# A change to a kernel

A Trainium2 kernel in Tile. Each change is traced through the code before it is run; then its result is given, and at the end why.

## The inputs

From the reference program:

~~~python
D_MODEL = 1024
BATCH = 1
SEQ = 512
DEPTH = 2
CHUNK = 64
HEAD_DIM = 64
RET_HEADS = 6
SB_HEADS = 6
GLA_HEADS = 4
RET_W = RET_HEADS * HEAD_DIM
SB_W = SB_HEADS * HEAD_DIM
GLA_W = GLA_HEADS * HEAD_DIM
GLA_GATE_RANK = 16
GLA_TAU = 16.0
D_FF = 2816
FFN_CONV = 3
SB_BLOCK = 128
ROPE_BASE = 10000.0
EPS = 1e-6
IN_COLS = 4 * RET_W + 3 * SB_W + 4 * GLA_W + GLA_GATE_RANK
kernel_name = "hybrid_retention_stickbreak_gla_convffn"
_drawn_inputs = setup_inputs
def setup_inputs(seed: int = 0) -> dict:
    key = jax.random.key(seed)
    ks = jax.random.split(key, 20)
    f32 = jnp.float32
    nrm = lambda k, shape, sc: jax.random.normal(k, shape, f32) * sc
    L, D = DEPTH, D_MODEL
    return {
        "x": nrm(ks[0], (BATCH, SEQ, D), 1.0),
        "c": nrm(ks[1], (BATCH, D), 1.0),
        "ada_w": nrm(ks[2], (L, D, 6 * D), 0.5 * D ** -0.5),
        "ada_b": nrm(ks[3], (L, 6 * D), 0.02),
        "pre_mix_g": 1.0 + nrm(ks[4], (L, D), 0.05),
        "post_mix_g": 1.0 + nrm(ks[5], (L, D), 0.05),
        "w_in": nrm(ks[6], (L, D, IN_COLS), D ** -0.5),
        "gla_w2": nrm(ks[7], (L, GLA_GATE_RANK, GLA_W), GLA_GATE_RANK ** -0.5),
        "gla_b": nrm(ks[8], (L, GLA_W), 0.1),
        "ret_norm_g": 1.0 + nrm(ks[9], (L, RET_W), 0.05),
        "gla_norm_g": 1.0 + nrm(ks[10], (L, GLA_W), 0.05),
        "w_out": nrm(ks[11], (L, D, D), D ** -0.5),
        "pre_ffn_g": 1.0 + nrm(ks[12], (L, D), 0.05),
        "post_ffn_g": 1.0 + nrm(ks[13], (L, D), 0.05),
        "w_up": nrm(ks[14], (L, D, 2 * D_FF), D ** -0.5),
        "conv_w": nrm(ks[15], (L, FFN_CONV, D_FF), FFN_CONV ** -0.5),
        "conv_b": nrm(ks[16], (L, D_FF), 0.02),
        "w_down": nrm(ks[17], (L, D_FF, D), D_FF ** -0.5),
    }
def setup_inputs(seed=0):
    import zlib
    import numpy as np
    out = dict(_drawn_inputs(seed))
    spreads = {}
    factors = {'gla_b': 6.36,
     'ret_norm_g': 4.789,
     'gla_norm_g': 5.187,
     'post_ffn_g': 2.82,
     'conv_b': 7.504}
    for name, (base, spread) in spreads.items():
        noise = np.random.default_rng([zlib.crc32(name.encode()), seed]).standard_normal(out[name].shape)
        drawn = base * np.exp(spread * noise) if base else spread * noise
        out[name] = __import__('jax').numpy.asarray(drawn.astype(out[name].dtype))
    for name, factor in factors.items():
        out[name] = (out[name] * factor).astype(out[name].dtype)
    return out
~~~

## The kernel

This version passes the check below. Parts that the changes do not touch are left out, as marked.

~~~python
import math
from contextlib import ExitStack
import numpy as np
import concourse.bass as bass
import concourse.tile as tile
from concourse import mybir
from concourse._compat import with_exitstack
F32 = mybir.dt.float32
F32R = mybir.dt.float32r
BF16 = mybir.dt.bfloat16
U32 = mybir.dt.uint32
AF = mybir.ActivationFunctionType
ALU = mybir.AluOpType
AX = mybir.AxisListType
P = 128
S = 512
D = 1024
KT = D // P
L = 2
FF = 2816
NF = FF // P
CH = 64
NCH = S // CH
NTB = S // P
RH, SH, GH = 6, 6, 4
EPS = 1e-6
TAU = 16.0
LEVELS = (64, 32, 16, 8, 4, 2)
TCOLS = (
    [("sq", j, 1536 + P * j) for j in range(3)]
    + [("sk", j, 1920 + P * j) for j in range(3)]
    + [("gq", j, 2688 + P * j) for j in range(2)]
    + [("gk", j, 2944 + P * j) for j in range(2)]
    + [("rq", j, P * j) for j in range(3)]
    + [("rk", j, 384 + P * j) for j in range(3)]
    + [("rg", j, 1152 + P * j) for j in range(3)]
    + [("gg", j, 3456 + P * j) for j in range(2)]
)
TIDX = {(n, j): i for i, (n, j, _) in enumerate(TCOLS)}
KPERM = (3, 4, 5, 6, 7, 0, 1, 2)
PV = {}
for _n, _w in (("pm", 8), ("pf", 8), ("sh1", 8), ("sc1", 8), ("sh2", 8), ("sc2", 8), ("cw", 3 * NF), ("cb", NF),
               ("rn", 3), ("gn", 2), ("gb", 2)):
    PV[_n] = sum(w for _, w in PV.values()), _w
NPV = sum(w for _, w in PV.values())
PV = {k: v[0] for k, v in PV.items()}
ADA_G = {"sh1": (0, 1), "sc1": (2, 3), "g1": (4, 5), "sh2": (6, 7), "sc2": (8, 9), "g2": (10, 11)}
@with_exitstack
# ... lines 49 to 58 stand in the diff
    po = ctx.enter_context(tc.tile_pool(name="po", bufs=1, space=bass.MemoryType.PSUM))
    pg = ctx.enter_context(tc.tile_pool(name="pg", bufs=1, space=bass.MemoryType.PSUM))
    cnt = [0]
# ... lines 62 to 69 stand in the diff
        return pj.tile([P, 512], F32, tag="pj", name=nm("pj"))
    def psz():
        return pz.tile([P, 512], F32, tag="pz", name=nm("pz"))
    def pso():
        return po.tile([P, 512], F32, tag="po", name=nm("po"))
# ... lines 75 to 82 stand in the diff
    def as32(t):
        return t.bitcast(F32)
    def const(name, shape, dt=F32):
        t = cp.tile(list(shape), dt, tag=name, name=name)
        ld(t, A[name])
        return t
    cT = const("cT", (P, KT))
    pv = [None, None]
    pv[0] = cp.tile([P, NPV], F32, tag="pv0", name="pv0")
    ld(pv[0], A["pv"][0])
    ident = const("ident", (P, P))
    ones = cp.tile([P, P], F32, tag="ones", name="ones")
    V.memset(ones, 1.0)
    onec = ones[:, 0:1]
    nhalf = cp.tile([P, 1], F32, tag="nhalf", name="nhalf")
# ... lines 98 to 126 stand in the diff
                modT[l, which] = cp.tile([P, KT], F32, tag=f"mod{l}{which}", name=f"mod{l}{which}")
            for j in range(4):
                PE.matmul(ps2[:, j : j + 1], R[:, j * P : (j + 1) * P], onec, start=True, stop=True)
            o = PV[which] + 4 * half
# ... lines 131 to 142 stand in the diff
    def make_A(l, n):
        a = cp.tile([P, KT], F32, tag=f"A{l}{n}", name=f"A{l}{n}")
        o = PV["pm" if n == 1 else "pf"]
        V.scalar_tensor_tensor(a, modT[l, f"sc{n}"], 1.0, pv[l][:, o : o + 8], ALU.add, ALU.mult)
        return a
    def rstd_of(parts):
        v = small(1)
        if len(parts) == 1:
            V.tensor_scalar(v, parts[0], 1.0 / D, EPS, ALU.mult, ALU.add)
        else:
            V.tensor_tensor(v, parts[0], parts[1], ALU.add)
            V.tensor_scalar(v, v, 1.0 / D, EPS, ALU.mult, ALU.add)
# ... lines 155 to 182 stand in the diff
        V.tensor_tensor(l_, raw, as32(h), ALU.subtract)
        return h, l_
    def mm3(o, lh, ll, rh, rl, start, stop, **k):
# ... lines 186 to 193 stand in the diff
    REG = ((0, 0, 512), (1, 0, 384), (2, 0, 256), (1, 384, 128))
    WID = (512, 512, 256)
    def scores(par, qh, ql, kh, kl):
        ps = [psz() for _ in range(3)]
        rows = slice(64 * par, 64 * par + 64)
        for i, (b, o, w) in enumerate(REG):
            ks, qs = slice(i * P, i * P + P), slice(i * P, S)
            first = i < 3
            mm3(ps[b][:, o : o + w], kh[rows, ks], kl[rows, ks], qh[rows, qs], ql[rows, qs], first, True,
                skip_group_check=True)
        return ps
    def weigh(at, v, oc):
        o = pso()
        for i, (b, off, w) in enumerate(REG):
            for par in range(2):
                PE.matmul(o[64 * par : 64 * par + 64, i * P : S], v[i][:, oc + 64 * par : oc + 64 * par + 64],
# ... lines 210 to 222 stand in the diff
        V.tensor_tensor(y, y, t, ALU.mult)
        return y
    def gated(o, gcol, gate):
        y = head_rstd(o)
        V.scalar_tensor_tensor(y, o, gcol, y, ALU.mult, ALU.mult)
        V.tensor_tensor(y, y, gate, ALU.mult)
        return split(y)
# ... lines 230 to 247 stand in the diff
    pend = []
# ... lines 249 to 292 stand in the diff
        def tile_T(n, j):
# ... lines 294 to 349 stand in the diff
                    for cpar in range(2):
                        c = 2 * tb + cpar
                        V.tensor_copy(
                            vbd[pr][c // 4][64 * h : 64 * h + 64, c % 4, 64 * h : 64 * h + 64],
# ... lines 354 to 403 stand in the diff
                    rows = slice(64 * h, 64 * h + 64)
                    for u in range(2):
                        us = slice(4 * u, 4 * u + 4)
                        if E3 is None:
                            V.tensor_copy(kbd[u][rows, :, rows], k3[rows, us, :])
                        else:
                            V.tensor_tensor(kbd[u][rows, :, rows], k3[rows, us, :], E3[rows, us, :], ALU.mult)
                ps = psz()
                for c in range(NCH):
                    cs = slice(c * CH, c * CH + CH)
                    PE.matmul(ps[:, cs], kbd[c // 4][:, c % 4, :], qt[:, cs], start=True, stop=True)
                p3 = ps.rearrange("p (c t) -> p c t", t=CH)
                if m is None:
                    SC.copy(sc, p3)
                else:
# ... lines 419 to 441 stand in the diff
                PE.matmul(pk[c % 2][:, (c // 2) * P : (c // 2) * P + P], kdT[rows, c // 2, :],
                          vtok[c // 2][rows, j * P : j * P + P], start=True, stop=True)
            for c in range(NCH - 1):
                for h in range(2):
                    rows = slice(64 * h, 64 * h + 64)
                    src = pk[c % 2][rows, (c // 2) * P + 64 * h : (c // 2) * P + 64 * h + 64]
                    dst = st[c // 4][rows, c % 4, rows]
                    if c == 0:
                        V.tensor_copy(dst, src)
                    else:
                        V.scalar_tensor_tensor(dst, st[(c - 1) // 4][rows, (c - 1) % 4, rows], dl[rows, c : c + 1],
                                               src, ALU.mult, ALU.add)
            o = pso()
            for c in range(NCH):
                cs = slice(c * CH, c * CH + CH)
# ... lines 457 to 481 stand in the diff
            V.tensor_tensor(a, a, cos, ALU.mult)
# ... lines 483 to 516 stand in the diff
            wh, wl = unit(A["wo"][l, 0, u], (P, 2, 512))
            for kk in range(2):
                k = KPERM[2 * u + kk]
                for tb in range(NTB):
                    cs = slice(tb * P, tb * P + P)
                    mm3(acc[tb], mh[k][:, cs], ml[k][:, cs], wh[:, kk, :], wl[:, kk, :], u + kk == 0, 2 * u + kk == 7)
        first = [close0(acc[tb], Gt[l, "g1"]) for tb in range(NTB)]
        ws = [unit(A["wo"][l, 1, u], (P, 2, 512)) for u in range(4)]
        for tb in range(NTB):
            cs = slice(tb * P, tb * P + P)
            ps = psz()
            for i in range(KT):
# ... lines 529 to 545 stand in the diff
            cw = [pvl[:, PV["cw"] + NF * i + j : PV["cw"] + NF * i + j + 1] for i in range(3)]
# ... lines 547 to 559 stand in the diff
            def step(w, u, tb):
                cs = slice(tb * P, tb * P + P)
                for kk in range(2):
                    k = 2 * u + kk
                    mm3(acc[tb], gh[k][:, cs], gl[k][:, cs], w[0][:, kk, :], w[1][:, kk, :], k == 0, k == NF - 1)
            late = 8 if half else 10
            for u in range(late):
                w = unit(A["wd"][l, half, u], (P, 2, 512))
                for tb in range(NTB):
                    step(w, u, tb)
            ws = [unit(A["wd"][l, half, u], (P, 2, 512)) for u in range(late, 11)]
            for tb in range(NTB):
# ... lines 572 to 623 stand in the diff
    i = np.arange(P)
    c["tri"] = np.where(i[:, None] >= i[None, :], -1.0, 0.0).astype(f)
    c["negones"] = np.full((P, P), -1.0, f)
    c["negm"] = np.where(i[:, None] >= i[None, :], -1e30, 0.0).astype(f)
    c["blk64"] = np.where(i[:, None] // 64 == i[None, :] // 64, 1.0 / 64, 0.0).astype(f)
    r = np.ones((P, S), f)
    r[:, ::CH] = 0.0
    c["reset"] = r
    s, t = np.arange(P)[:, None] % CH, np.arange(CH)[None, :]
    c["lev"] = np.ascontiguousarray(
        np.stack([(s // m == t // m) & (s // (m // 2) != t // (m // 2)) for m in LEVELS], 1)).astype(np.uint32)
    half = 32
    freqs = (f(10000.0) ** (-np.arange(half, dtype=f) / f(half))).astype(f)
    ang = (np.arange(S, dtype=f)[None, :] * freqs[:, None]).astype(f)
    cos, sin = np.cos(ang).astype(f), np.sin(ang).astype(f)
    c["cos"] = np.tile(cos, (4, 1))
    c["sin"] = np.concatenate([-sin, sin, -sin, sin], 0)
    lg = np.log1p(-(2.0 ** (-5.0 - np.arange(RH))))
    s, t = np.arange(P)[:, None], np.arange(S)[None, :]
    rel = np.where(s // CH == t // CH, np.abs(t - s), t - s)
    c["decay"] = np.stack([np.where(t // CH >= s // CH, np.exp(g * np.maximum(rel, 0)) * 0.125, 0.0) for g in lg]).astype(f)
    return c
def layout(i):
    i = {k: np.asarray(v) for k, v in i.items()}
    o = {"x": np.ascontiguousarray(i["x"][0]), "cT": np.ascontiguousarray(i["c"][0].reshape(KT, P).T)}
    c = np.ascontiguousarray
    def per(v):
        return v.reshape(L, -1, P).transpose(0, 2, 1)
    ab = i["ada_b"].reshape(L, 6, D)
    o["pv"] = c(np.concatenate(
        [per(i["pre_mix_g"]), per(i["pre_ffn_g"]), per(ab[:, 0]), per(ab[:, 1]), per(ab[:, 3]), per(ab[:, 4])]
        + [per(i["conv_w"][:, n]) for n in range(3)]
        + [per(i["conv_b"]), per(i["ret_norm_g"]), per(i["gla_norm_g"]), per(i["gla_b"])], 2))
    o["gbias"] = c(ab[:, [2, 5]])
    o["gpost"] = c(np.stack([i["post_mix_g"], i["post_ffn_g"]], 1))
    o["gla_w2"] = c(i["gla_w2"])
    o["ada"] = c(i["ada_w"].reshape(L, 4, 2, P, 12, 512).transpose(0, 4, 1, 3, 2, 5))
    w = i["w_in"]
    o["wT"] = c(np.stack([w[:, :, a : a + P].reshape(L, KT, P, P).transpose(0, 2, 1, 3).reshape(L, P, KT * P)
                          for _, _, a in TCOLS], 1))
# ... lines 664 to 676 left out
def kernel(**inputs):
# ... lines 678 to 681 left out
    A = {n: nc.dram_tensor(n, a.shape, mybir.dt.from_np(a.dtype), kind="ExternalInput").ap() for n, a in arrays.items()}
# ... lines 683 to 687 left out
~~~

## The check

Each version is built for the chip and then run in the instruction-level simulator with its race detector on. The run must end, and the outputs must be finite and agree with the reference within bounds. A version can fail by a data race, a semaphore race, a deadlock, NaN or inf, wrong values, a read of memory that it has not written, or a refusal by the build. The simulator fills memory that was never written with NaN and refuses most reads of bytes that still belong to an earlier tile. Tile gives a tile its slot at its first write; tiles of one tag take their slots in the order in which the code first writes them, while other ready work may be reordered; a deadlock over slots is found when the kernel is built.

## Change 1, to the kernel above

~~~diff
--- before.py
+++ after.py
@@ -49,10 +49,14 @@
 def trunk(ctx: ExitStack, tc: tile.TileContext, A, out, dbg=None):
     nc = tc.nc
     cp = ctx.enter_context(tc.tile_pool(name="cp", bufs=1))
-    tp = ctx.enter_context(tc.tile_pool(name="tp", bufs=58))
+    tiles = {t: ctx.enter_context(tc.tile_pool(name=f"t{t}", bufs=n))
+             for t, n in (("m", 22), ("gl", 14), ("ge", 4), ("gv", 8), ("hl", 6))}
     rp = ctx.enter_context(tc.tile_pool(name="rp", bufs=3))
+    ap_ = ctx.enter_context(tc.tile_pool(name="ap_", bufs=3))
     hp = ctx.enter_context(tc.tile_pool(name="hp", bufs=4))
     lp = ctx.enter_context(tc.tile_pool(name="lp", bufs=4))
+    dp = ctx.enter_context(tc.tile_pool(name="dp", bufs=1, space=bass.MemoryType.DRAM))
+    hnp = ctx.enter_context(tc.tile_pool(name="hnp", bufs=1))
     sp = ctx.enter_context(tc.tile_pool(name="sp", bufs=16))
     pj = ctx.enter_context(tc.tile_pool(name="pj", bufs=2, space=bass.MemoryType.PSUM))
     pz = ctx.enter_context(tc.tile_pool(name="pz", bufs=4, space=bass.MemoryType.PSUM))
@@ -62,8 +66,8 @@
     def nm(s):
         cnt[0] += 1
         return f"{s}_{cnt[0]}"
-    def T(shape=(P, 512), dt=F32):
-        return tp.tile(list(shape), dt, tag="t", name=nm("t"))
+    def T(tag="m", shape=(P, 512), dt=F32):
+        return tiles[tag].tile(list(shape), dt, tag=tag, name=nm(tag + "_"))
     def small(n):
         return sp.tile([P, 8], F32, tag="s", name=nm("s"))[:, :n]
     def psj():
@@ -75,8 +79,12 @@
     def psg():
         return pg.tile([P, 512], F32, tag="pg", name=nm("pg"))
     V, SC, G, PE = nc.vector, nc.scalar, nc.gpsimd, nc.tensor
-    def ld(t, src):
-        nc.sync.dma_start(t, src)
+    lastw = [None]
+    def ld(t, src, gated=False):
+        if gated:
+            with tc.issue_after(lastw[0].ins):
+                return nc.sync.dma_start(t, src)
+        return nc.sync.dma_start(t, src)
     def tap(name, ap):
         if dbg is not None and name in dbg:
             ld(dbg[name], ap)
@@ -98,29 +106,48 @@
     V.memset(nhalf, -0.5)
     epsc = cp.tile([P, 1], F32, tag="epsc", name="epsc")
     V.memset(epsc, EPS)
-    x = [cp.tile([P, D], F32, tag=f"x{tb}", name=f"x{tb}") for tb in range(NTB)]
+    xs = [A["x"][tb * P : tb * P + P, :] for tb in range(NTB)]
     csil = cp.tile([P, KT, 32], F32, tag="csil", name="csil")
     G.memset(csil, 0.0)
-    SC.activation(csil[:, :, 0], cT, AF.Silu)
+    last = SC.activation(csil[:, :, 0], cT, AF.Silu)
+    tables = [None]
+    def act_tables(after):
+        with tc.issue_after(after.ins):
+            tables[0] = SC.preload_act_table_set("natural_log_exp_and_others")
+    last_act = [None]
+    def act(*a, **k):
+        with tc.issue_after(tables[0].ins):
+            last_act[0] = SC.activation(*a, **k)
+    act_tables(last)
+    last = None
+    junk = cp.tile([P, 512], BF16, tag="junk", name="junk")
     modT = {}
     Gt = {}
-    def ada_mm(l, g):
+    def ada_pe(l, g, tags):
         ps = psg()
-        for u in range(4):
-            raw = rp.tile([P, 2, 512], F32, tag="raw", name=nm("raw"))
-            ld(raw, A["ada"][l, g, u])
-            for kk in range(2):
-                k = 2 * u + kk
-                q = k % 4
-                PE.matmul(ps[32 * q : 32 * q + 32, :], csil[:, k, :], raw[:, kk, :], start=(k < 4), stop=(k >= 4),
-                          tile_position=(0, 32 * q))
-        return ps
-    def ada(l, g):
+        for k in range(KT):
+            raw = T(tags[k])
+            ld(raw, A["ada"][l, g, k // 2, :, k % 2, :])
+            q = k % 4
+            PE.matmul(ps[32 * q : 32 * q + 32, :], csil[:, k, :], raw, start=(k < 4), stop=(k >= 4),
+                      tile_position=(0, 32 * q))
+        R = T()
+        SC.copy(R, ps)
+        return R
+    def ada_dve(l, g):
+        R = T("hl")
+        for k in range(KT):
+            raw = ap_.tile([P, 512], F32, tag="ada", name=nm("ada"))
+            lastw[0] = ld(raw, A["ada"][l, g, k // 2, :, k % 2, :])
+            if k == 0:
+                V.tensor_scalar(R, raw, csil[:, k, 0:1], None, ALU.mult)
+            else:
+                V.scalar_tensor_tensor(R, raw, csil[:, k, 0:1], R, ALU.mult, ALU.add)
+        return R
+    def ada(l, g, tags=None):
         which = [n for n, gs in ADA_G.items() if g in gs][0]
         half = ADA_G[which].index(g)
-        ps = ada_mm(l, g)
-        R = T()
-        SC.copy(R, ps)
+        R = ada_dve(l, g) if tags is None else ada_pe(l, g, tags)
         ps2 = psg()
         if which[0] == "s":
             if (l, which) not in modT:
@@ -131,12 +158,12 @@
             V.tensor_tensor(modT[l, which][:, 4 * half : 4 * half + 4], ps2[:, 0:4], pv[l][:, o : o + 4], ALU.add)
         else:
             if (l, which) not in Gt:
-                Gt[l, which] = cp.tile([P, D], F32, tag=which, name=f"{which}_{l}")
-            bb, pg_ = T(), T()
+                Gt[l, which] = cp.tile([P, D], F32, tag="gate", name=f"{which}_{l}")
+            bb, pg_ = T("hl"), T("hl")
             cs = slice(half * 512, half * 512 + 512)
             n = 0 if which == "g1" else 1
-            ld(bb, A["gbias"][l, n, cs].partition_broadcast(P))
-            ld(pg_, A["gpost"][l, n, cs].partition_broadcast(P))
+            ld(bb, A["gbias"][l, n, cs].partition_broadcast(P), True)
+            ld(pg_, A["gpost"][l, n, cs].partition_broadcast(P), True)
             PE.matmul(ps2, ones, R, start=True, stop=True)
             V.tensor_tensor(bb, ps2, bb, ALU.add)
             V.tensor_tensor(Gt[l, which][:, cs], bb, pg_, ALU.mult)
@@ -155,28 +182,35 @@
         r = small(1)
         G.tensor_tensor(r, v, nhalf, ALU.pow)
         return r
-    def prenorm(tb, a, sh, hi, lo):
-        junk = T((P, D), BF16)
-        ss = small(1)
-        SC.activation(junk, x[tb], AF.Square, accum_out=ss)
-        r = rstd_of([ss])
+    def load_x(tb):
+        xt = [T("gv"), T("gv")]
+        for h in range(2):
+            ld(xt[h], xs[tb][:, h * 512 : h * 512 + 512], lastw[0] is not None)
+        return xt
+    def square_sums(xt):
+        ss = [small(1), small(1)]
+        for h in range(2):
+            SC.activation(junk, xt[h], AF.Square, accum_out=ss[h])
+        return ss
+    def prenorm(tb, xt, a, sh, hi, lo):
+        r = rstd_of(square_sums(xt))
         cs = slice(tb * P, tb * P + P)
         for h in range(2):
-            xn = T()
-            V.tensor_scalar(xn, x[tb][:, h * 512 : h * 512 + 512], r, None, ALU.mult)
+            xn = T("hl")
+            V.tensor_scalar(xn, xt[h], r, None, ALU.mult)
             ps = psj()
             for j in range(4):
                 PE.transpose(ps[:, j * P : j * P + P], xn[:, j * P : j * P + P], ident)
-            f = T()
+            f = T("hl", (P, 4, P))
             for j in range(4):
                 k = 4 * h + j
-                js = slice(j * P, j * P + P)
-                SC.activation(hi[k][:, cs], ps[:, js], AF.Identity, bias=sh[:, k : k + 1], scale=a[:, k : k + 1])
-                V.tensor_scalar(f[:, js], ps[:, js], a[:, k : k + 1], sh[:, k : k + 1], ALU.mult, ALU.add)
-                V.tensor_tensor(lo[k][:, cs], f[:, js], as32(hi[k][:, cs]), ALU.subtract)
+                V.tensor_scalar(f[:, j, :], ps[:, j * P : j * P + P], a[:, k : k + 1], sh[:, k : k + 1], ALU.mult, ALU.add)
+            ks = slice(4 * h, 4 * h + 4)
+            SC.copy(hi[:, tb, ks, :], f)
+            V.tensor_tensor(lo[:, tb, ks, :], f, as32(hi[:, tb, ks, :]), ALU.subtract)
     def unit(src, shape=(P, 1024)):
         raw = rp.tile(list(shape), F32, tag="raw", name=nm("raw"))
-        ld(raw, src)
+        lastw[0] = ld(raw, src)
         h = hp.tile(list(shape), F32R, tag="hi", name=nm("hi"))
         l_ = lp.tile(list(shape), F32R, tag="lo", name=nm("lo"))
         SC.copy(h, raw)
@@ -186,8 +220,8 @@
         PE.matmul(o, lh, rh, start=start, stop=False, **k)
         PE.matmul(o, lh, rl, start=False, stop=False, **k)
         PE.matmul(o, ll, rh, start=False, stop=stop, **k)
-    def split(ps):
-        h, l_ = T(dt=F32R), T(dt=F32R)
+    def split(ps, th="m", tl="m"):
+        h, l_ = T(th, dt=F32R), T(tl, dt=F32R)
         SC.copy(h, ps)
         V.tensor_tensor(l_, ps, as32(h), ALU.subtract)
         return h, l_
@@ -210,13 +244,13 @@
                           at[par][b][:, off : off + w], start=(i == 0), stop=(i == 3), skip_group_check=True)
         return o
     def head_rstd(o):
-        sq = T()
+        sq = T("hl")
         SC.activation(sq, o, AF.Square)
         ps = psz()
         PE.matmul(ps, C["blk64"], sq, start=True, stop=True)
-        y, t = T(), T()
-        SC.activation(y, ps, AF.Ln, bias=epsc, scale=1.0)
-        SC.activation(y, y, AF.Exp, scale=-0.5)
+        y, t = T("hl"), T("hl")
+        act(y, ps, AF.Ln, bias=epsc, scale=1.0)
+        act(y, y, AF.Exp, scale=-0.5)
         V.tensor_tensor(t, y, y, ALU.mult)
         V.scalar_tensor_tensor(t, ps, EPS, t, ALU.add, ALU.mult)
         V.tensor_scalar(t, t, -0.5, 1.5, ALU.mult, ALU.add)
@@ -230,18 +264,17 @@
     C = {}
     def late_consts():
         for n in ("tri", "negones"):
-            t = T((P, P))
+            t = T("hl", (P, P))
             ld(t, A[n])
             C[n] = cp.tile([P, P], F32R, tag=n, name=n)
             V.tensor_copy(C[n], t)
-        t = T((P, P))
+        t = T("hl", (P, P))
         ld(t, A["negm"])
         C["negm"] = cp.tile([P, P], BF16, tag="negm", name="negmb")
         V.tensor_copy(C["negm"], t)
         C["identb"] = cp.tile([P, P], BF16, tag="identb", name="identb")
         V.tensor_copy(C["identb"], ident)
         C["blk64"] = const("blk64", (P, P))
-        C["reset"] = const("reset", (P, S))
         C["lev"] = const("lev", (P, len(LEVELS), CH), U32)
         pv[1] = cp.tile([P, NPV], F32, tag="pv1", name="pv1")
         ld(pv[1], A["pv"][1])
@@ -249,44 +282,63 @@
     def fill():
         if pend:
             ada(*pend.pop(0))
-    def proj_T(w, hnh, hnl, ps=None, cols=slice(0, S)):
+    def proj_T(w, hnh, hnl, ps=None, blocks=slice(0, NTB)):
         ps = psj() if ps is None else ps
         wh, wl = w
+        o = ps.rearrange("p (b t) -> p b t", t=P)[:, blocks, :]
         for k in range(KT):
             ks = slice(k * P, k * P + P)
-            mm3(ps[:, cols], wh[:, ks], wl[:, ks], hnh[k][:, cols], hnl[k][:, cols], k == 0, k == KT - 1)
+            mm3(o, wh[:, ks], wl[:, ks], hnh[:, blocks, k, :], hnl[:, blocks, k, :], k == 0, k == KT - 1)
         return ps
-    def proj_tok(src, n, hnh, hnl, use):
+    def proj_tok(src, n, hnh, hnl, use, halves=False):
         ws = []
         for u in range(4):
             h, l_ = unit(src[u], (P, 2, n))
             ws.append((h, l_))
+        if halves:
+            acc = [psz() for _ in range(NTB)]
+            for half in range(2):
+                for tb in range(NTB):
+                    cs = slice(tb * P, tb * P + P)
+                    for k in range(4 * half, 4 * half + 4):
+                        wh, wl = ws[k // 2]
+                        mm3(acc[tb][:, :n], hnh[:, tb, k, :], hnl[:, tb, k, :], wh[:, k % 2, :], wl[:, k % 2, :], k == 0,
+                            k == KT - 1)
+                    if half:
+                        use(tb, acc[tb])
+            return
         for tb in range(NTB):
             cs = slice(tb * P, tb * P + P)
             ps = psj()
             for k in range(KT):
                 wh, wl = ws[k // 2]
-                mm3(ps[:, :n], hnh[k][:, cs], hnl[k][:, cs], wh[:, k % 2, :], wl[:, k % 2, :], k == 0, k == KT - 1)
+                mm3(ps[:, :n], hnh[:, tb, k, :], hnl[:, tb, k, :], wh[:, k % 2, :], wl[:, k % 2, :], k == 0, k == KT - 1)
             use(tb, ps)
     def close0(ps, g):
-        junk = T((P, 512), BF16)
         ss = small(1)
         SC.activation(junk, ps, AF.Square, accum_out=ss)
         y = T()
         V.tensor_tensor(y, ps, g[:, 0:512], ALU.mult)
         return ss, y
-    def close1(tb, ps, g, first):
+    def close1(tb, ps, g, first, last=False):
         ss0, y0 = first
-        junk = T((P, 512), BF16)
         ss = small(1)
         SC.activation(junk, ps, AF.Square, accum_out=ss)
-        y = T()
+        y = T("ge")
         V.tensor_tensor(y, ps, g[:, 512:1024], ALU.mult)
         r = rstd_of([ss0, ss])
-        V.scalar_tensor_tensor(x[tb][:, 0:512], y0, r, x[tb][:, 0:512], ALU.mult, ALU.add)
-        V.scalar_tensor_tensor(x[tb][:, 512:1024], y, r, x[tb][:, 512:1024], ALU.mult, ALU.add)
+        xt = load_x(tb)
+        for h, yh in enumerate((y0, y)):
+            V.scalar_tensor_tensor(xt[h], yh, r, xt[h], ALU.mult, ALU.add)
+        dst = out[tb * P : tb * P + P, :]
+        if not last:
+            dst = dp.tile([P, D], F32, tag=f"x{tb}", name=nm(f"x{tb}"))
+            xs[tb] = dst
+        for h in range(2):
+            ld(dst[:, h * 512 : h * 512 + 512], xt[h])
+        return xt
     def new_hn():
-        return [T(dt=F32R) for _ in range(KT)], [T(dt=F32R) for _ in range(KT)]
+        return [hnp.tile([P, NTB, KT, P], F32R, tag=t, name=nm(t)) for t in ("hnh", "hnl")]
     def mixer(l, hnh, hnl, after):
         pvl = pv[l]
         mh, ml = [None] * KT, [None] * KT
@@ -294,56 +346,16 @@
             return proj_T(unit(A["wT"][l, TIDX[n, j]]), hnh, hnl)
         sv, rv = [None] * NTB, [None] * NTB
         def use_sv(tb, ps):
-            sv[tb] = T((P, 384))
+            sv[tb] = T("m", (P, 384))
             SC.copy(sv[tb], ps[:, 0:384])
-        proj_tok(A["wsv"][l], 384, hnh, hnl, use_sv)
-        def sb_head(par, qh, ql, kh, kl):
-            ps = scores(par, qh, ql, kh, kl)
-            Lh, Ll, at = [None] * 3, [None] * 3, [None] * 3
-            for i, (b, o, w) in enumerate(REG):
-                PE.matmul(ps[b][:, o : o + P], C["identb"], C["negm"], start=False, stop=True, skip_group_check=True)
-            for b in (2, 1, 0):
-                w = WID[b]
-                z = ps[b][:, :w]
-                e = T()
-                SC.activation(e[:, :w], z, AF.Abs)
-                SC.activation(e[:, :w], e[:, :w], AF.Exp, scale=-1.0)
-                SC.activation(e[:, :w], e[:, :w], AF.Ln, bias=onec, scale=1.0)
-                V.scalar_tensor_tensor(e[:, :w], z, 0.0, e[:, :w], ALU.max, ALU.add)
-                Lh[b], Ll[b] = T(dt=F32R), T(dt=F32R)
-                SC.copy(Lh[b][:, :w], e[:, :w])
-                V.tensor_tensor(Ll[b][:, :w], e[:, :w], as32(Lh[b][:, :w]), ALU.subtract)
-                at[b] = e
-            for i in (3, 2, 1, 0):
-                b, o, w = REG[i]
-                for i2 in range(i, 4):
-                    b2, o2, w2 = REG[i2]
-                    m = C["tri"] if i2 == i else C["negones"]
-                    d = (i2 - i) * P
-                    for X in (Lh, Ll):
-                        PE.matmul(ps[b][:, o + d : o + w], m, X[b2][:, o2 : o2 + w2], start=False, stop=True,
-                                  skip_group_check=True)
-            for b in (2, 1, 0):
-                SC.activation(at[b][:, : WID[b]], ps[b][:, : WID[b]], AF.Exp)
-            return at
-        for j in range(3):
-            ps = tile_T("sq", j)
-            qh, ql = T(dt=F32R), T(dt=F32R)
-            SC.activation(qh, ps, AF.Copy, scale=0.125)
-            V.scalar_tensor_tensor(ql, ps, 0.125, as32(qh), ALU.mult, ALU.subtract)
-            kh, kl = split(tile_T("sk", j))
-            fill()
-            at = [sb_head(par, qh, ql, kh, kl) for par in range(2)]
-            o = weigh(at, sv, P * j)
-            mh[3 + j], ml[3 + j] = split(o)
-            tap(f"sb{l}{j}", as32(mh[3 + j]))
+        proj_tok(A["wsv"][l], 384, hnh, hnl, use_sv, l == 0)
         vtok, glrT, gq, gk = [None] * NTB, None, [None] * 2, [None] * 2
-        vbd = [[T((P, 4, P)) for _ in range(2)] for _ in range(2)]
+        vbd = [[T("gv", (P, 4, P)) for _ in range(2)] for _ in range(2)]
         for a in vbd:
             for t in a:
                 G.memset(t, 0.0)
         def use_gv(tb, ps):
-            vtok[tb] = T((P, 272))
+            vtok[tb] = T("gv", (P, 272))
             SC.copy(vtok[tb], ps[:, 0:272])
             for pr in range(2):
                 for h in range(2):
@@ -354,50 +366,50 @@
                             vtok[tb][64 * cpar : 64 * cpar + 64, pr * P + 64 * h : pr * P + 64 * h + 64],
                         )
         proj_tok(A["wgv"][l], 272, hnh, hnl, use_gv)
-        for j in range(2):
-            gq[j] = T()
-            SC.activation(gq[j], tile_T("gq", j), AF.Copy, scale=0.125)
-            gk[j] = T()
-            SC.copy(gk[j], tile_T("gk", j))
-            fill()
-        w2 = T((16, 256))
-        ld(w2, A["gla_w2"][l])
+        reset = cp.tile([P, S], F32, tag="reset", name=nm("reset"))
+        ld(reset, A["reset"], True)
+        w2 = cp.tile([16, 256], F32, tag="w2", name=nm("w2"))
+        ld(w2, A["gla_w2"][l], True)
         ps = psz()
         for tb in range(NTB):
             PE.transpose(ps[0:16, tb * P : tb * P + P], vtok[tb][:, 256:272], ident)
-        glrT = T((16, S))
+        glrT = cp.tile([16, S], F32, tag="glrT", name=nm("glrT"))
         SC.copy(glrT, ps[0:16, :])
         go = [None, None]
-        for j in range(2):
+        def gla_pair(j):
+            gq[j] = T("gl")
+            SC.activation(gq[j], tile_T("gq", j), AF.Copy, scale=0.125)
+            gk[j] = T("gl")
+            SC.copy(gk[j], tile_T("gk", j))
             ps = psz()
             PE.matmul(ps, w2[:, j * P : j * P + P], glrT, start=True, stop=True)
             gb = pvl[:, PV["gb"] + j : PV["gb"] + j + 1]
-            a, b = T(), T()
+            a, b = T("gl"), T()
             SC.activation(a, ps, AF.Abs, bias=gb, scale=1.0)
-            SC.activation(a, a, AF.Exp, scale=-1.0)
-            SC.activation(a, a, AF.Ln, bias=onec, scale=1.0)
+            act(a, a, AF.Exp, scale=-1.0)
+            act(a, a, AF.Ln, bias=onec, scale=1.0)
             V.tensor_scalar(b, ps, gb, 0.0, ALU.add, ALU.min)
-            V.tensor_tensor(a, a, b, ALU.subtract)
-            V.tensor_tensor_scan(b, C["reset"], a, 0.0, ALU.mult, ALU.add)
+            gate_ = G.tensor_tensor(a, a, b, ALU.subtract)
+            V.tensor_tensor_scan(b, reset, a, 0.0, ALU.mult, ALU.add)
             tap(f"b{l}{j}", b)
-            sc = T((P, NCH, CH))
-            kb = [[T((P, 4, P)) for _ in range(2)] for _ in range(2)]
-            for t in kb[0] + kb[1]:
-                G.memset(t, 0.0)
+            sc = T("gl", (P, NCH, CH))
+            kbd = [T("gl", (P, 4, P)) for _ in range(2)]
+            with tc.issue_after(gate_.ins):
+                for t in kbd:
+                    G.memset(t, 0.0)
             k3 = gk[j].rearrange("p (c t) -> p c t", t=CH)
             for n, m in enumerate((None,) + LEVELS):
-                kbd = kb[n % 2]
                 if m is None:
                     E3, qt = None, gq[j]
                 else:
-                    E = T()
+                    E = T("ge")
                     bv = b.rearrange("p (n h t) -> p n h t", h=2, t=m // 2)
                     Ev = E.rearrange("p (n h t) -> p n h t", h=2, t=m // 2)
                     r = bv[:, :, 0, m // 2 - 1 : m // 2].to_broadcast([P, S // m, m // 2])
                     V.tensor_tensor(Ev[:, :, 0, :], r, bv[:, :, 0, :], ALU.subtract)
                     V.tensor_tensor(Ev[:, :, 1, :], bv[:, :, 1, :], r, ALU.subtract)
-                    SC.activation(E, E, AF.Exp, scale=-1.0 / TAU)
-                    qt = T()
+                    act(E, E, AF.Exp, scale=-1.0 / TAU)
+                    qt = T("ge")
                     V.tensor_tensor(qt, gq[j], E, ALU.mult)
                     E3 = E.rearrange("p (c t) -> p c t", t=CH)
                 for h in range(2):
@@ -419,23 +431,24 @@
                     V.copy_predicated(sc, C["lev"][:, n - 1, :].unsqueeze(1).to_broadcast([P, NCH, CH]), p3)
             tap(f"gs{l}{j}", sc.rearrange("p c t -> p (c t)"))
             b3 = b.rearrange("p (c t) -> p c t", t=CH)
-            kd, qd = T(), T()
+            kd, qd = T("gl"), T()
             V.tensor_tensor(kd.rearrange("p (c t) -> p c t", t=CH), b3[:, :, CH - 1 : CH].to_broadcast([P, NCH, CH]),
                             b3, ALU.subtract)
-            SC.activation(kd, kd, AF.Exp, scale=-1.0 / TAU)
+            act(kd, kd, AF.Exp, scale=-1.0 / TAU)
             V.tensor_tensor(kd, kd, gk[j], ALU.mult)
-            SC.activation(qd, b, AF.Exp, scale=-1.0 / TAU)
+            act(qd, b, AF.Exp, scale=-1.0 / TAU)
             V.tensor_tensor(qd, qd, gq[j], ALU.mult)
             dl = small(NCH)
-            SC.activation(dl, b3[:, :, CH - 1], AF.Exp, scale=-1.0 / TAU)
+            act(dl, b3[:, :, CH - 1], AF.Exp, scale=-1.0 / TAU)
             ps = psz()
             for tb in range(NTB):
                 PE.transpose(ps[:, tb * P : tb * P + P], kd[:, tb * P : tb * P + P], ident)
-            kdT = T((P, NTB, P))
+            kdT = T("gl", (P, NTB, P))
             SC.copy(kdT, ps.rearrange("p (b t) -> p b t", t=P))
-            st = [T((P, 4, P)) for _ in range(2)]
-            for t in st:
-                G.memset(t, 0.0)
+            st = [T("gl", (P, 4, P)) for _ in range(2)]
+            with tc.issue_after(gate_.ins):
+                for t in st:
+                    G.memset(t, 0.0)
             pk = [psz(), psz()]
             for c in range(NCH - 1):
                 rows = slice(64 * (c % 2), 64 * (c % 2) + 64)
@@ -457,25 +470,67 @@
                 PE.matmul(o[:, cs], vbd[j][c // 4][:, c % 4, :], sc[:, c, :], start=True, stop=(c == 0))
                 if c:
                     PE.matmul(o[:, cs], st[(c - 1) // 4][:, (c - 1) % 4, :], qd[:, cs], start=False, stop=True)
-            go[j] = T()
+            go[j] = T("gl")
             SC.copy(go[j], o)
             tap(f"go{l}{j}", go[j])
+        def sb_head(par, qh, ql, kh, kl):
+            ps = scores(par, qh, ql, kh, kl)
+            Lh, Ll, at = [None] * 3, [None] * 3, [None] * 3
+            for i, (b, o, w) in enumerate(REG):
+                PE.matmul(ps[b][:, o : o + P], C["identb"], C["negm"], start=False, stop=True, skip_group_check=True)
+            for b in (2, 1, 0):
+                w = WID[b]
+                z = ps[b][:, :w]
+                e = T()
+                SC.activation(e[:, :w], z, AF.Abs)
+                act(e[:, :w], e[:, :w], AF.Exp, scale=-1.0)
+                act(e[:, :w], e[:, :w], AF.Ln, bias=onec, scale=1.0)
+                V.scalar_tensor_tensor(e[:, :w], z, 0.0, e[:, :w], ALU.max, ALU.add)
+                Lh[b], Ll[b] = T("hl", dt=F32R), T("hl", dt=F32R)
+                SC.copy(Lh[b][:, :w], e[:, :w])
+                V.tensor_tensor(Ll[b][:, :w], e[:, :w], as32(Lh[b][:, :w]), ALU.subtract)
+                at[b] = e
+            for i in (3, 2, 1, 0):
+                b, o, w = REG[i]
+                for i2 in range(i, 4):
+                    b2, o2, w2 = REG[i2]
+                    m = C["tri"] if i2 == i else C["negones"]
+                    d = (i2 - i) * P
+                    for X in (Lh, Ll):
+                        PE.matmul(ps[b][:, o + d : o + w], m, X[b2][:, o2 : o2 + w2], start=False, stop=True,
+                                  skip_group_check=True)
+            for b in (2, 1, 0):
+                act(at[b][:, : WID[b]], ps[b][:, : WID[b]], AF.Exp)
+            return at
+        def sb_pair(j):
+            ps = tile_T("sq", j)
+            qh, ql = T(dt=F32R), T(dt=F32R)
+            SC.activation(qh, ps, AF.Copy, scale=0.125)
+            V.scalar_tensor_tensor(ql, ps, 0.125, as32(qh), ALU.mult, ALU.subtract)
+            kh, kl = split(tile_T("sk", j))
+            fill()
+            at = [sb_head(par, qh, ql, kh, kl) for par in range(2)]
+            o = weigh(at, sv, P * j)
+            mh[3 + j], ml[3 + j] = split(o)
+            tap(f"sb{l}{j}", as32(mh[3 + j]))
         def use_rv(tb, ps):
             m = small(RH)
             v3 = ps[:, 0:384].rearrange("p (h e) -> p h e", e=64)
             V.tensor_reduce(m, v3, AX.X, ALU.add)
             V.tensor_scalar(m, m, 1.0 / 64, None, ALU.mult)
-            rv[tb] = T((P, 384))
+            rv[tb] = T("m", (P, 384))
             V.tensor_tensor(rv[tb].rearrange("p (h e) -> p h e", e=64), v3,
                             m.unsqueeze(2).to_broadcast([P, RH, 64]), ALU.subtract)
-        proj_tok(A["wrv"][l], 384, hnh, hnl, use_rv)
-        cos, sin = T(), T()
-        ld(cos, A["cos"])
-        ld(sin, A["sin"])
+        trig = []
         ro = [None] * 3
         def rotated(n, j):
             ps = tile_T(n, j)
-            a, b = T(), T()
+            if not trig:
+                trig.extend((T("gl"), T("gl")))
+                ld(trig[0], A["cos"], True)
+                ld(trig[1], A["sin"], True)
+            cos, sin = trig
+            a, b = T("gl"), T("gl")
             SC.copy(a, ps)
             for q in range(4):
                 ld(b[32 * q : 32 * q + 32, :], a[32 * (q ^ 1) : 32 * (q ^ 1) + 32, :])
@@ -483,34 +538,52 @@
             V.tensor_tensor(b, b, sin, ALU.mult)
             V.tensor_tensor(a, a, b, ALU.add)
             return split(a)
-        for j in range(3):
+        def ret_pair(j):
             qh, ql = rotated("rq", j)
             kh, kl = rotated("rk", j)
             fill()
             at = []
             for par in range(2):
-                dm = T()
-                ld(dm, A["decay"][2 * j + par])
+                dm = T("gl")
+                ld(dm, A["decay"][2 * j + par], True)
                 ps = scores(par, qh, ql, kh, kl)
                 s3 = [T() for _ in range(3)]
                 for b, o, w in REG:
                     V.tensor_tensor(s3[b][:, o : o + w], ps[b][:, o : o + w], dm[:, 0:w], ALU.mult)
                 at.append(s3)
             o = weigh(at, rv, P * j)
-            ro[j] = T()
+            ro[j] = T("gv")
             SC.copy(ro[j], o)
             tap(f"ro{l}{j}", ro[j])
+        gates = (("gg", 0), ("gg", 1), ("rg", 0), ("rg", 1), ("rg", 2))
         gate = {}
-        for n, j in (("gg", 0), ("gg", 1), ("rg", 0), ("rg", 1), ("rg", 2)):
-            gate[n, j] = T()
-            SC.activation(gate[n, j], tile_T(n, j), AF.Silu)
+        def gate_proj():
+            for n, j in gates:
+                gate[n, j] = T("gv")
+                SC.copy(gate[n, j], tile_T(n, j))
+        def silus():
+            for n, j in gates:
+                with tc.issue_after(last_act[0].ins):
+                    last_act[0] = SC.activation(gate[n, j], gate[n, j], AF.Silu)
+            act_tables(last_act[0])
+        gla_pair(0)
+        sb_pair(0)
+        gla_pair(1)
+        sb_pair(1)
+        proj_tok(A["wrv"][l], 384, hnh, hnl, use_rv)
+        sb_pair(2)
+        ret_pair(0)
+        ret_pair(1)
+        gate_proj()
+        silus()
         for j in range(2):
             mh[6 + j], ml[6 + j] = gated(go[j], pvl[:, PV["gn"] + j : PV["gn"] + j + 1], gate["gg", j])
+        ret_pair(2)
         for j in range(3):
             mh[j], ml[j] = gated(ro[j], pvl[:, PV["rn"] + j : PV["rn"] + j + 1], gate["rg", j])
         for k in range(KT):
             tap(f"mx{l}{k}", as32(mh[k]))
-        while pend and pend[0] == (l, 4) or pend and pend[0] == (l, 5):
+        while pend and pend[0] in ((l, 4), (l, 5)):
             fill()
         acc = [psz() for _ in range(NTB)]
         for u in range(4):
@@ -529,17 +602,17 @@
                 k = KPERM[i]
                 wh, wl = ws[i // 2]
                 mm3(ps, mh[k][:, cs], ml[k][:, cs], wh[:, i % 2, :], wl[:, i % 2, :], i == 0, i == 7)
-            close1(tb, ps, Gt[l, "g1"], first[tb])
-            after(tb)
+            after(tb, close1(tb, ps, Gt[l, "g1"], first[tb]))
     def ffn(l, hnh, hnl, after):
         pvl = pv[l]
         gh, gl = [None] * NF, [None] * NF
+        gtags = ["m"] * 18 + ["gv"] * 8 + ["ge"] * 4 + ["gl"] * 14
         lead = {}
         ws = [unit(A["wu"][l, n]) for n in range(4)]
         for n in range(4):
-            lead[n] = proj_T(ws[n], hnh, hnl, psz(), slice(0, 256))
+            lead[n] = proj_T(ws[n], hnh, hnl, psz(), slice(0, 2))
         for n in range(4):
-            proj_T(ws[n], hnh, hnl, lead[n], slice(256, 512))
+            proj_T(ws[n], hnh, hnl, lead[n], slice(2, 4))
         for j in range(NF):
             pa = lead[2 * j] if 2 * j in lead else proj_T(unit(A["wu"][l, 2 * j]), hnh, hnl)
             a = T()
@@ -547,13 +620,15 @@
             SC.activation(a, pa, AF.Identity, bias=pvl[:, PV["cb"] + j : PV["cb"] + j + 1], scale=cw[2])
             V.scalar_tensor_tensor(a[:, 1:S], pa[:, 0 : S - 1], cw[1], a[:, 1:S], ALU.mult, ALU.add)
             V.scalar_tensor_tensor(a[:, 2:S], pa[:, 0 : S - 2], cw[0], a[:, 2:S], ALU.mult, ALU.add)
-            SC.activation(a, a, AF.Gelu_apprx_tanh)
+            gelu = SC.activation(a, a, AF.Gelu_apprx_tanh)
             pb = lead[2 * j + 1] if 2 * j + 1 in lead else proj_T(unit(A["wu"][l, 2 * j + 1]), hnh, hnl)
             V.tensor_tensor(a, a, pb, ALU.mult)
-            gh[j], gl[j] = split(a)
+            gh[j], gl[j] = split(a, *gtags[2 * j : 2 * j + 2])
             tap(f"g{l}{j}", as32(gh[j]))
             if j % 2 == 1:
                 fill()
+        if l < L - 1:
+            act_tables(gelu)
         first = None
         for half in range(2):
             acc = [psz() for _ in range(NTB)]
@@ -572,52 +647,65 @@
                 for u in range(late, 11):
                     step(ws[u - late], u, tb)
                 if half:
-                    close1(tb, acc[tb], Gt[l, "g2"], first[tb])
-                    after(tb)
+                    after(tb, close1(tb, acc[tb], Gt[l, "g2"], first[tb], l == L - 1))
             if not half:
                 first = [close0(acc[tb], Gt[l, "g2"]) for tb in range(NTB)]
-    for g in range(4):
-        ada(0, g)
+    hn = new_hn()
+    xt0 = [load_x(tb) for tb in range(NTB)]
+    A1 = cp.tile([P, KT], F32, tag="A01", name="A01")
+    xT = [T() for _ in range(KT)]
     for tb in range(NTB):
-        ld(x[tb], A["x"][tb * P : tb * P + P, :])
+        cs = slice(tb * P, tb * P + P)
+        r = rstd_of(square_sums(xt0[tb]))
+        for h in range(2):
+            V.tensor_scalar(xt0[tb][h], xt0[tb][h], r, None, ALU.mult)
+            ps = psj()
+            for j in range(4):
+                PE.transpose(ps[:, j * P : j * P + P], xt0[tb][h][:, j * P : j * P + P], ident)
+            for j in range(4):
+                (SC.copy if j % 2 else V.tensor_copy)(xT[4 * h + j][:, cs], ps[:, j * P : j * P + P])
+    tags = iter((["gl"] * 14 + ["ge"] * 4 + ["hl"] * 6) * 2)
+    for half in range(2):
+        for g in (half, 2 + half):
+            ada(0, g, [next(tags) for _ in range(8)])
+        ks = slice(4 * half, 4 * half + 4)
+        V.scalar_tensor_tensor(A1[:, ks], modT[0, "sc1"][:, ks], 1.0, pv[0][:, PV["pm"] + 4 * half : PV["pm"] + 4 * half + 4],
+                               ALU.add, ALU.mult)
+        for k in range(4 * half, 4 * half + 4):
+            a, b = A1[:, k : k + 1], modT[0, "sh1"][:, k : k + 1]
+            x3 = xT[k].rearrange("p (b t) -> p b t", t=P)
+            SC.activation(hn[0][:, :, k, :], x3, AF.Identity, bias=b, scale=a)
+            V.tensor_scalar(xT[k], xT[k], a, b, ALU.mult, ALU.add)
+            V.tensor_tensor(hn[1][:, :, k, :], x3, as32(hn[0][:, :, k, :]), ALU.subtract)
     late_consts()
-    pend += [(0, g) for g in range(4, 12)]
-    hn = new_hn()
-    A1 = make_A(0, 1)
-    for tb in range(NTB):
-        prenorm(tb, A1, modT[0, "sh1"], *hn)
-    for k in range(KT):
-        tap(f"hn{k}", as32(hn[0][k]))
+    pend += [(0, g) for g in range(4, 10)]
     for l in range(L):
         box = {}
-        def after_mix(tb):
+        def after_mix(tb, xt):
             if tb == 0:
-                while pend and pend[0][0] == l and pend[0][1] < 10:
+                while pend:
                     fill()
                 box["hn"] = new_hn()
                 box["A"] = make_A(l, 2)
-            prenorm(tb, box["A"], modT[l, "sh2"], *box["hn"])
+            prenorm(tb, xt, box["A"], modT[l, "sh2"], *box["hn"])
         mixer(l, hn[0], hn[1], after_mix)
-        for tb in range(NTB):
-            tap(f"xm{l}{tb}", x[tb])
         hn2 = box["hn"]
-        while pend and pend[0][0] == l:
-            fill()
+        pend += [(l, 10), (l, 11)]
         if l == 0:
-            pend += [(1, g) for g in range(12)]
-        def after_ffn(tb):
+            pend += [(1, g) for g in (0, 1, 2, 3, 6, 7, 8, 9)]
+        def after_ffn(tb, xt):
             if l == L - 1:
-                ld(out[tb * P : tb * P + P, :], x[tb])
                 return
             if tb == 0:
-                while pend and pend[0] < (l + 1, 4):
+                while pend:
                     fill()
                 box["hn1"] = new_hn()
                 box["A1"] = make_A(l + 1, 1)
-            prenorm(tb, box["A1"], modT[l + 1, "sh1"], *box["hn1"])
+            prenorm(tb, xt, box["A1"], modT[l + 1, "sh1"], *box["hn1"])
         ffn(l, hn2[0], hn2[1], after_ffn)
         if l < L - 1:
             hn = box["hn1"]
+            pend += [(1, 4), (1, 5)]
 def constants():
     f = np.float32
     c = {"ident": np.eye(P, dtype=f)}
~~~

### Trace

1. The diff in order:
- Pools: `tp` (58) becomes tags m 22, gl 14, ge 4, gv 8, hl 6. New pools are `ap_` 3, DRAM `dp` and `hnp`.
- `ld` gains `gated`, using `lastw`.
- Resident `x` goes. `xs`, one `junk`, table preloads and `act` arrive.
- `ada_pe` and `ada_dve` replace `ada_mm`. `Gt` uses one tag, "gate".
- `load_x`, `square_sums` and `prenorm` are new or rewritten, and hn is two `[P, NTB, KT, P]` tiles.
- `proj_T` and `proj_tok` take block views. `close1` reads and writes x through DRAM.
- The mixer becomes `gla_pair`, `sb_pair` and `ret_pair`, reordered, with one `kbd` set and a late Silu.
- ffn gains `gtags`. The start-up and the `pend` lists are rewritten.

2. SBUF space, in bytes per partition. The tags take 54*2048 = 110592, `rp` 12288, `ap_` 6144, `hp` and `lp` 32768, `hnp` 2*16384 = 32768, `sp` 512, giving 195072. In `cp`: cT 32, pv 2*576, ident and ones 1024, nhalf and epsc 64, csil 1024, junk 1024, eight mod tiles 256, gate 4096, tri and negones 1024, negm and identb 512, blk64 512, lev 1536, reset 2048, w2 1024, glrT 2048, four A tiles 128. That is 17504. The total is 212576 against 208 KiB = 212992, the usable figure of the Trainium skill, "SBUF — State Buffer", which marks it approximate. It fits by a few hundred bytes.

3. `ada_dve`: does it compute the same product? R[p, n] is the sum over k of raw_k[p, n]*csil[p, k, 0]. The later `PE.matmul(ps2[:, j : j + 1], R[...], onec)` or `ones` sums over partitions, giving the full contraction. In `ada_pe` the rows other than 32q come from zeroed csil columns, so the same sum holds. The start-up takes 4*8 = 32 tags out of 48. Equal values.

4. `lastw[0].ins` with None? `load_x` passes `lastw[0] is not None`, False at first. The other gated loads follow `unit` or `ada_dve`, which set it. Each added edge points to an earlier SP instruction, so the edges alone make no cycle. The same holds for `gate_`, `tables` and `last_act`, the last set by gla's `act` before `silus`.

5. Start-up. xt0 takes gv 8 of 8; xT takes m 8 and R a ninth. `for g in (half, 2 + half)` fills sh1 and sc1 for columns 4*half to 4*half+3, and `A1[:, ks]` reads just those. `SC.activation(hn[0][:, :, k, :], x3, ...)` reads xT before the in-place `V.tensor_scalar`; `lo` then subtracts hi from the new value. Tile orders that write after that read. All (tb, k) blocks are written before `proj_tok` reads them.

6. Tag m in the mixer. Does sb_pair(2) overrun 22? sv 4, mh/ml of two pairs 4, rv 4, q/k 4, e 6 make 22. Then `split(o)` needs two more; they come from at, sv or q/k, whose last readers are `weigh` or `scores`, none waiting on the split. In ret_pair(2): mh/ml for 3..7 take 10, rv 4, q/k 4, first s3 3 = 21. The second s3 needs q/k back; their last readers are the second `scores`, whose psz banks come back from the first head's multiplies. The wait resolves. Afterwards mh/ml 16 plus four `close0` y make 20.

7. Tags gl, gv, ge, hl. A gla pair takes gq, gk, a, sc, kbd 2, kd, kdT, st 2, go = 11; the second adds go0, 12 of 14. ret holds go 2, trig 2, a, b and dm within 14. gv: vbd 4 + vtok 4 = 8, released after gla_pair(1); later ro 3 + gate 5 = 8. ge: E and qt in turn. hl: one head takes Lh/Ll 6; the second head waits for the first head's PE reads, which precede it. A `fill` takes at most 3.

8. ffn. `gtags` puts j 0..8 in m (18), 9..12 in gv, 13 and 14 in ge, 15..21 in gl. With `a` the m count stays below 22; after half 0, four y make it 22. Does `load_x` in `close1` then wait for ever on gv held by gh/gl? In half 1 `late = 8`, so u 0..7, k 0..15, finish for all tb before the per-tb loop. The gv and ge tiles hold k 9..14, so they are released by reads earlier than `close1(0)`. The prenorm there uses only hl. This is the tightest spot, and `late = 8 if half else 10` closes it.

9. hn with one buffer. The new FFN hn is first written in `after(0)`, after `gate_proj`, `ret_pair(2)` and every projection that reads the old hn; none comes later. In the ffn, hn2's last read is the j = 21 projection. No cycle.

10. x through DRAM. mixer 0 loads the input and stores `dp` tag x{tb}. ffn 0 loads `xs[tb]` before `dst = dp.tile(...)` is written, and the store depends on xt, which that load filled. A DMA that reads bytes of an earlier DMA needs a semaphore wait (the Trainium skill, "DMA: Bandwidth & Descriptors"); both go through pool tiles that Tile tracks. Last round: `dst` is `out`, both halves written for every tb.

11. "gate" with one slot. g1 of layer 0 is written by (0,4) and (0,5), read to the end of the mixer; (0,10) is filled in the ffn. pend there holds 2 + 8 = 10 entries, with 11 fills at odd j. (1,4) and (1,5) join after ffn 0, so g2 has been read. mixer 0 has six entries and six fills. In layer 1 (1,10) and (1,11) are filled before `close0`. No gate is replaced early.

12. GLA. One `kbd` is rewritten each level, only on `kbd[u][rows, :, rows]`; off-diagonal zeros stay from the memsets. The write waits for the last level's matmuls. `G.tensor_tensor(a, a, b, ...)` has only SBUF operands, legal for GpSimd. `reset`, `w2` and `glrT` are written before the scan and matmul in each layer.

13. PSUM and views. `proj_tok` with halves uses four psz banks, one group each, start at k = 0 and stop at k = 7. `proj_T` with blocks 0:2 then 2:4 covers columns 0..255, then 256..511, 512 at most; the first group is complete before the second start clears bits. hn blocks agree with the output view in count, 128 contiguous each.

14. Activation sets. Silu runs on an SBUF copy with later exp and ln gated on a fresh preload. The Trainium skill, "ScalarE: Activation LUTs", says a back-end pass puts a load before every activation that needs one. The preload builder is unseen and is not held against the version.

15. No fault followed from any step. The riskiest new access is the gv load of x in `close1` while gh/gl fill the tag, closed by `late = 8`. The margin of a few hundred bytes is the remaining doubt. The forecast is a pass.

Verdict before the run: it passes the check (chance of passing: 83 in 100).

### Result

The version passed the check.

## Why change 1 passed

A near version deadlocked:

~~~text
DeadlockException: Deadlock detected!
Tile g1_1_4580 (needed by I-4587, InstTensorTensor from kernel.py::159) is waiting for a slot of tag 'gate' of pool 'cp' (bufs=1); all of that tag's slots are held by g2_0_3607.
Tile hl__1104_5944 (needed by I-5946, InstActivation from kernel.py::296) is waiting for a slot of tag 'hl' of pool 'thl' (bufs=6); all of that tag's slots are held by hl__1065_5602, hl__1066_5603, hl__887_4581, hl__888_4582, hl__918_4752, hl__919_4753.
Tile pz_1116_5964 (needed by I-5974, InstMatmult from kernel.py::209) is waiting for a slot of tag 'pz' of pool 'pz' (bufs=4); all of that tag's slots are held by pz_1067_5610, pz_1068_5611, pz_1069_5612, pz_1070_5613.
[cut]
~~~

From that version to this one (the hunks that bear on the fault; 12 others are left out):

~~~diff
--- before.py
+++ after.py
@@ -629,20 +651,38 @@
             if not half:
                 first = [close0(acc[tb], Gt[l, "g2"]) for tb in range(NTB)]
-    for g in range(4):
-        ada(0, g)
+    hn = new_hn()
     xt0 = [load_x(tb) for tb in range(NTB)]
+    A1 = cp.tile([P, KT], F32, tag="A01", name="A01")
+    xT = [T() for _ in range(KT)]
+    for tb in range(NTB):
+        cs = slice(tb * P, tb * P + P)
+        r = rstd_of(square_sums(xt0[tb]))
+        for h in range(2):
+            V.tensor_scalar(xt0[tb][h], xt0[tb][h], r, None, ALU.mult)
+            ps = psj()
+            for j in range(4):
+                PE.transpose(ps[:, j * P : j * P + P], xt0[tb][h][:, j * P : j * P + P], ident)
+            for j in range(4):
+                (SC.copy if j % 2 else V.tensor_copy)(xT[4 * h + j][:, cs], ps[:, j * P : j * P + P])
+    tags = iter((["gl"] * 14 + ["ge"] * 4 + ["hl"] * 6) * 2)
+    for half in range(2):
+        for g in (half, 2 + half):
+            ada(0, g, [next(tags) for _ in range(8)])
+        ks = slice(4 * half, 4 * half + 4)
+        V.scalar_tensor_tensor(A1[:, ks], modT[0, "sc1"][:, ks], 1.0, pv[0][:, PV["pm"] + 4 * half : PV["pm"] + 4 * half + 4],
+                               ALU.add, ALU.mult)
+        for k in range(4 * half, 4 * half + 4):
+            a, b = A1[:, k : k + 1], modT[0, "sh1"][:, k : k + 1]
+            x3 = xT[k].rearrange("p (b t) -> p b t", t=P)
+            SC.activation(hn[0][:, :, k, :], x3, AF.Identity, bias=b, scale=a)
+            V.tensor_scalar(xT[k], xT[k], a, b, ALU.mult, ALU.add)
+            V.tensor_tensor(hn[1][:, :, k, :], x3, as32(hn[0][:, :, k, :]), ALU.subtract)
     late_consts()
-    pend += [(0, g) for g in range(4, 12)]
-    hn = new_hn()
-    A1 = make_A(0, 1)
-    for tb in range(NTB):
-        prenorm(tb, xt0[tb], A1, modT[0, "sh1"], *hn)
-    for k in range(KT):
-        tap(f"hn{k}", as32(hn[0][k]))
+    pend += [(0, g) for g in range(4, 10)]
     for l in range(L):
         box = {}
         def after_mix(tb, xt):
             if tb == 0:
-                while pend and pend[0][0] == l and pend[0][1] < 10:
+                while pend:
                     fill()
                 box["hn"] = new_hn()
@@ -651,13 +691,12 @@
         mixer(l, hn[0], hn[1], after_mix)
         hn2 = box["hn"]
-        while pend and pend[0][0] == l:
-            fill()
+        pend += [(l, 10), (l, 11)]
         if l == 0:
-            pend += [(1, g) for g in range(12)]
+            pend += [(1, g) for g in (0, 1, 2, 3, 6, 7, 8, 9)]
         def after_ffn(tb, xt):
             if l == L - 1:
                 return
             if tb == 0:
-                while pend and pend[0] < (l + 1, 4):
+                while pend:
                     fill()
                 box["hn1"] = new_hn()
@@ -667,4 +706,5 @@
         if l < L - 1:
             hn = box["hn1"]
+            pend += [(1, 4), (1, 5)]
 def constants():
     f = np.float32
~~~

The easiest place to break is the single slot of `Gt`, `cp.tile([P, D], F32, tag="gate", ...)`. g1 and g2 of both layers take turns in it, so each must be first written after the previous one's last reader.

The near version queued `pend += [(1, g) for g in range(12)]` before `ffn(0)`. A fill runs at every odd `j`, so the fifth, at j = 9, is `ada(1, 4)`, which writes g1 of layer 1. g2 of layer 0 still has its readers ahead, in `close0` and `close1` of that same ffn. Those reads come later in the code and need `pz` slots for `acc`; in the near version they likely need an `hl` slot as well, though the printed `close0` and `close1` take none. The message agrees: `g1_1_4580` waits for `gate`, held by `g2_0_3607`. Four of the six held `hl` tiles have numbers that fit the `bb`, `pg_` pairs of the two g1 fills (likely), and later tiles queue behind them.

This version queues `(0, 1, 2, 3, 6, 7, 8, 9)` for layer 1 and adds `pend += [(1, 4), (1, 5)]` only after `ffn(0)`. g2 is queued after each mixer by `pend += [(l, 10), (l, 11)]`, when g1 has been read; `range(4, 10)` keeps it out of mixer 0. That a tile waits for its tag's slot comes from the message and the stated slot rule. The near version stops in the build, so nothing of it reaches a chip.

The trace in hindsight. The forecast was right. Step 11 decides it: ten entries against eleven fills in ffn 0, with (1,4) and (1,5) joining after `ffn(0)`, so g2 of layer 0 has been read. Step 15 instead ranked the `gv` load in `close1` as riskiest; step 8 had closed that correctly with k 0..15 finished first. The space sum recounts to 195072 + 17504 = 212576, and the build accepted it, which settles the doubt about the margin for the builder. Step 14 left the preload builder open; the build accepted the call, which settles it for the builder, and the chip was not run.

To carry over. When tiles of successive layers share a one-slot tag and are filled from a queue, count the fills and find which entry first writes the slot, then compare that with the last reader of the tile before it.
